# A change to a kernel

A Trainium2 kernel in raw Bass. Each change is traced through the code before it is run; then its result is given, and at the end why.

## The inputs

From the reference program:

~~~python
D_MODEL = 1024
BATCH = 1
SEQ = 1024
DEPTH = 1
DEC_BATCH = 8
DEC_SEQ = 4
PAST_LEN = 4096
PAGE_SIZE = 128
N_HEADS = 8
QK_NOPE = 64
QK_ROPE = 32
V_DIM = 64
Q_LORA = 384
KV_LORA = 256
CONV_DIM = 512
CONV_WIDTH = 31
D_FF = 2816
N_MEM = 256
MEM_HEADS = 4
MEM_HEAD_DIM = D_MODEL // MEM_HEADS
ROPE_BASE = 10000.0
EPS = 1e-6
QUERY_BLOCK = 128
NEG_INF = -1e30
ATTN_SCALE = (QK_NOPE + QK_ROPE) ** -0.5
MEM_SCALE = MEM_HEAD_DIM ** -0.5
D_IN = Q_LORA + KV_LORA + QK_ROPE + 2 * CONV_DIM
D_MIX = N_HEADS * V_DIM + CONV_DIM
kernel_name = 'hymba_mla_conformer_macaron_decoder_step'
~~~

The reference program's inputs, by name, type and shape:

~~~text
x_prompt: float32 [1, 1024, 1024]
x_sample: float32 [8, 4, 1024]
mem_prompt: float32 [1, 256, 1024]
cache_kv_latent: float32 [1, 320, 128, 256]
cache_k_rope: float32 [1, 320, 128, 32]
state_conv: float32 [1, 8, 30, 512]
cache_mem_k: float32 [1, 8, 256, 4, 256]
cache_mem_v: float32 [1, 8, 256, 4, 256]
page_table: int32 [8, 32]
ffn1_norm: float32 [1, 1024]
ffn1_w_gate: float32 [1, 1024, 2816]
ffn1_w_up: float32 [1, 1024, 2816]
ffn1_w_down: float32 [1, 2816, 1024]
mix_norm: float32 [1, 1024]
w_in: float32 [1, 1024, 1696]
q_norm: float32 [1, 384]
w_q_up: float32 [1, 384, 768]
kv_norm: float32 [1, 256]
w_k_up: float32 [1, 256, 8, 64]
w_v_up: float32 [1, 256, 8, 64]
conv_w: float32 [1, 31, 512]
conv_b: float32 [1, 512]
conv_ln_g: float32 [1, 512]
conv_ln_b: float32 [1, 512]
w_out: float32 [1, 1024, 1024]
cross_norm: float32 [1, 1024]
mem_norm: float32 [1, 1024]
w_cq: float32 [1, 1024, 1024]
w_mk: float32 [1, 1024, 1024]
w_mv: float32 [1, 1024, 1024]
w_co: float32 [1, 1024, 1024]
ffn2_norm: float32 [1, 1024]
ffn2_w_gate: float32 [1, 1024, 2816]
ffn2_w_up: float32 [1, 1024, 2816]
ffn2_w_down: float32 [1, 2816, 1024]
final_norm: float32 [1024]
~~~

## The kernel

This version passes the check below. Parts that the changes do not touch are left out, as marked.

~~~python
from contextlib import ExitStack
import numpy as np
import concourse.bass as bass
from concourse import mybir
F32 = mybir.dt.float32
F32R = mybir.dt.float32r
I32 = mybir.dt.int32
ALU = mybir.AluOpType
ACT = mybir.ActivationFunctionType
AX_X = mybir.AxisListType.X
P = 128
D_MODEL = 1024
SEQ = 1024
DEC_BATCH = 8
DEC_SEQ = 4
PAST_LEN = 4096
PAGE = 128
N_HEADS = 8
QK_NOPE = 64
QK_ROPE = 32
QK = QK_NOPE + QK_ROPE
V_DIM = 64
Q_LORA = 384
KV_LORA = 256
CONV_DIM = 512
CONV_WIDTH = 31
# ... lines 27 to 35 left out
NS = DEC_BATCH * DEC_SEQ
T = SEQ + NS
NTT = 3
TT = T // NTT
KC = D_MODEL // P
QT = SEQ // P
PAST = CONV_WIDTH - 1
# ... lines 43 to 52 left out
US = PAST + SEQ + DEC_BATCH * (PAST + DEC_SEQ)
U_S0 = PAST + SEQ
# ... lines 55 to 66 left out
G_LNG = 57
G_LNB = 61
N_G = 65
C_IDENT = 0
C_ONES = 128
C_CMASK = 256
C_ROT = 384
C_SEL = C_ROT + P
# ... lines 75 to 79 left out
C_SIN = C_COS + T
# ... lines 81 to 87 left out
    half = QK_ROPE // 2
# ... lines 89 to 108 left out
class Steps:
    def __init__(self, eng, sem):
        self.eng, self.sem, self.base, self.n, self.stack = eng, sem, 0, 0, []
    def mark(self, ins):
        ins.then_inc(self.sem, 1)
        self.n += 1
# ... lines 115 to 123 left out
def hybrid_layer(nc, a, o):
    ctx = ExitStack()
    with ctx:
        base0 = -(-nc.sbuf_base // 32) * 32
        limit = nc.sbuf_usable_end
        def at(name, shape, off, dt=F32):
            size = 4
            for s in shape[1:]:
                size *= s
            assert off + size <= limit, (name, off, size, limit)
            return nc.alloc_sbuf_tensor_at(name, shape, dt, offset=off)
        cur = [base0]
        def put(name, shape, dt=F32):
            off = cur[0]
# ... lines 138 to 142 left out
        x_off = cur[0]
# ... lines 144 to 152 left out
        gains = put("gains", [P, N_G])
        conv_w = put("conv_w", [P, 4, CONV_WIDTH])
        epsc = put("epsc", [P, 1])
# ... lines 156 to 159 left out
        c_s = put("c_s", [P, 2, NS])
        c_snat = put("c_snat", [P, KV_LORA])
        kr_s = put("kr_s", [P, NS])
        rest = cur[0]
        ident = const[:, C_IDENT:C_IDENT + P]
        ones = const[:, C_ONES:C_ONES + P]
        h_hi = at("h_hi", [P, KC, T], rest, F32R)
        h_lo = at("h_lo", [P, KC, T], rest + 4 * KC * T, F32R)
        h_end = rest + 8 * KC * T
        GMAX = max(FF_GROUPS)
        g_hi = at("g_hi", [P, GMAX, T], h_end, F32R)
        g_lo = at("g_lo", [P, GMAX, T], h_end + 4 * GMAX * T, F32R)
        tmp_ffn = h_end + 8 * GMAX * T
        x_in = at("x_in", [P, 2, D_MODEL], h_end)
# ... lines 174 to 183 stand in the diff
        nt_ffn = late_tiles("_ffn", tmp_ffn, tmp_ffn + 24 * TT, tmp_ffn + 36 * TT, tmp_ffn + 48 * TT)
        silu_t = at("silu_t", [P, NTT, TT], tmp_ffn)
        gated = at("gated", [P, NTT, TT], tmp_ffn + 12 * TT)
        z = at("z", [P, 6, T], h_end)
        z_end = h_end + 4 * 6 * T
        o_off = (limit - 4 * 9 * 512) // 32 * 32
# ... lines 190 to 202 stand in the diff
        st_in = at("st_in", [120, 2, CONV_DIM], x_off + 4 * 9 * (KV_LORA + QK_ROPE) + 4096)
# ... lines 204 to 220 stand in the diff
        SLOT = 4 * ROW_KEYS * KV_LORA
        kr_off = rest + SLOT
        c_off = [rest] + [kr_off + 8 * ROW_KEYS * QK_ROPE + n * SLOT for n in range(SLOTS - 1)]
        c_nat = [at("c_nat%d" % n, [P, ROW_KEYS, KV_LORA], off) for n, off in enumerate(c_off)]
        kr_nat = at("kr_nat", [P, 2, ROW_KEYS * QK_ROPE], kr_off)
# ... lines 226 to 274 left out
        ps = ctx.enter_context(nc.psum_tensor("ps", [P, 8, 512], F32))
# ... lines 276 to 289 left out
        def product(pe, out, slot, c0, m, hi, lo, start, stop, first_of_unit=False):
# ... lines 291 to 295 left out
        gains_in_d, pages_in, aux_landed, rows_done = (
            sem(n) for n in ("gains_landed_and_ring", "pages_in_and_ring", "aux_landed", "rows_done"))
# ... lines 298 to 307 left out
            sem(n) for n in ("u_sig", "u_mul", "st_dve", "krot_mm_and_st_pe", "kr_done", "kvt_pe_krs_mm_and_cst_pe", "kvt_act",
                             "cst_act", "ns_done", "k_mm", "k_act", "v_mm", "v_dve"))
        st_pe, krs_mm, cs_mmx = (krot_mm, NTT), (kvt_pe, QT + 1), (kvt_pe, QT + 2)
# ... lines 311 to 313 left out
        x_moved, ropes_in, wq_split = sem("x_kept_and_back"), sem("ropes_in_and_ring"), sem("wq_split")
# ... lines 315 to 338 left out
        steps = Steps(nc.vector, chain)
# ... lines 340 to 362 left out
        sin = const[0:QK_ROPE, C_SIN:C_SIN + T]
        rot4 = const[:, C_ROT:C_ROT + P]
        rot = const[QK_NOPE:QK, C_ROT + QK_NOPE:C_ROT + QK]
        sel = const[QK_NOPE:QK, C_SEL:C_SEL + QK_ROPE]
        sel4 = const[QK_NOPE:QK, C_SEL:C_SEL + P]
        fold = const[:, C_FOLD:C_FOLD + P]
        ident_r = const[QK_NOPE:QK, C_IDENT + QK_NOPE:C_IDENT + QK]
        un_done = sem("un_done")
        uy_f = uy[:, :, :].rearrange("p a b -> p (a b)")
# ... lines 372 to 397 left out
        xo_hi, xo_lo = ([x[:, 0:4, SEQ:T].rearrange("p (h c) n -> p c h n", c=2) for x in pair]
                        for pair in ((h_hi, hx_hi), (h_lo, hx_lo)))
        norm_ends = [0, 0, 0]
# ... lines 401 to 491 stand in the diff
                                                         Norm.s_hi, Norm.s_lo)
            def __init__(self, g0, nt, hi, lo, early=True, split=True):
                self.g0, self.nt, self.rs, self.hi, self.lo, self.early = g0, nt, nt["rs"], hi, lo, early
                self.of, self.ot = norm_ends[:2]
                norm_ends[0] += KC * NTT
                norm_ends[1] += NTT
                if split:
                    self.splits_follow()
# ... lines 500 to 502 left out
            def split_done(self, tt, k=KC - 1):
                return self.s_lo, self.oh + (NTT * k + tt + 1 if self.early else KC * tt + k + 1)
# ... lines 505 to 545 left out
            def sum(self, pe, tt):
                pe.wait_ge(self.s_acc, self.of + NTT * (KC - 1) + tt + 1 if self.of else KC * (tt + 1))
                if tt >= 2:
                    pe.wait_ge(self.s_rt, self.ot + tt - 1)
                pe.matmul(ps[:, 6 + tt % 2, 0:TT], ones, self.nt["acc"][:, tt, :], start=True, stop=True).then_inc(self.s_ms, KC)
# ... lines 551 to 553 left out
            def root(self, act, tt):
                act.wait_ge(self.s_ms, self.of + KC * (tt + 1))
                if tt >= 2:
                    act.wait_ge(self.s_rs, self.ot + tt - 1)
                act.activation(self.nt["rt"][:, tt % 2, :], ps[:, 6 + tt % 2, 0:TT], ACT.Sqrt, bias=epsc[:, 0:1],
                               scale=1.0 / D_MODEL).then_inc(self.s_rt, 1)
# ... lines 560 to 565 left out
            def low(self, dve, tt, k):
                dve.wait_ge(self.s_hi, self.oh + (NTT * k + tt + 1 if self.early else KC * tt + k + 1))
                dve.scalar_tensor_tensor(
                    out=self.lo(k, tt * TT, TT), in0=x_res[:, k, tt * TT:(tt + 1) * TT],
                    scalar=gains[:, self.g0 + k:self.g0 + k + 1], in1=self.hi(k, tt * TT, TT).bitcast(F32),
                    op0=ALU.mult, op1=ALU.subtract).then_inc(self.s_lo, 1)
# ... lines 572 to 596 left out
            def __init__(self, nth, u0, norm, nxt, wg, wu, wd):
                self.u0, self.wg, self.wu, self.wd = u0, wg, wu, wd
                self.oc, self.od, self.nth = nth * self.CHUNKS, nth * self.DOWNS, nth
                self.norm, self.nxt = norm, nxt
# ... lines 601 to 667 left out
            def act(self, act):
                self.norm.roots(act)
                for r in range(FF_ROUNDS):
                    for gi, (c0, n) in enumerate(FF_SIZES):
                        with act.Fori(0, n) as c:
                            chunk = r * FF_SPAN + c0 + c
                            for tt in range(NTT):
                                act.wait_ge(self.gate_scaled, self.oc + NTT * chunk + tt + NTT + 1)
                                act.activation(silu_t[:, tt, :], silu_t[:, tt, :], ACT.Silu).then_inc(self.silu_done, 1)
                            for tt in range(NTT):
                                act.wait_ge(self.mul_done, self.oc + NTT * chunk + tt + NTT + 1)
                                act.activation(g_hi[:, bass.ds(c, 1), tt * TT:(tt + 1) * TT], gated[:, tt:tt + 1, :],
                                               ACT.Copy).then_inc(self.ghi_done, 1)
                for k in range(KC):
                    value = 2 * NTT + self.od + self.DOWNS - NTT * KC + NTT * k
                    if self.nth == 0:
                        self.nxt.taken_up(act, k, self.x_ready, value)
                        continue
                    for tt in range(NTT):
                        act.wait_ge(self.x_ready, value + tt + 1)
                        self.nxt.square(act, k, tt)
                    for tt in range(NTT):
                        x = x_res[:, k, tt * TT:(tt + 1) * TT]
                        act.wait_ge(self.nxt.s_sq, self.nxt.of + NTT * k + tt + 1)
                        act.activation(x, x, ACT.Copy, scale=gains[:, G_FINAL + k:G_FINAL + k + 1]).then_inc(y_gained[0], 1)
# ... lines 693 to 761 left out
        class OutProjection:
            mm_done, taken = sem("linear_mm"), sem("linear_taken")
            BLOCKS = 2 * KC
            def __init__(self, nth, name, u0, nxt, hi, lo):
                self.nxt, self.u0, self.o, self.hi, self.lo = nxt, u0, nth * NTT * self.BLOCKS, hi, lo
                self.w = a[name][0].rearrange("(k p) f -> p k f", p=P)
# ... lines 768 to 809 left out
            def act(self, act):
                for mb in range(KC):
                    self.nxt.taken_up(act, mb, self.taken, self.o + 2 * NTT + NTT * KC + NTT * mb)
# ... lines 813 to 822 left out
        ffn1_n = LateNorm(G_FFN1, nt_ffn, h_high, h_low, early=False)
        mix_n = LateNorm(G_MIX, nt_ffn, h_high, h_low)
# ... lines 825 to 835 stand in the diff
        fin_n = LateNorm(G_FINAL, nt_ffn, None, None, split=False)
        w_co = OutProjection(1, "w_co", U_CO, ffn2_n, hc_high, hc_low)
        ffn2 = FFN(1, U_FFN2, ffn2_n, fin_n, a["ffn2_w_gate"][0], a["ffn2_w_up"][0], a["ffn2_w_down"][0])
        TOK = [(t * P, P) for t in range(QT)] + [(SEQ, NS)]
# ... lines 840 to 842 left out
        def _(sp):
            sp.dma_start(const[:, :], a["const"]).then_inc(const_in, 16)
            for i, (c0, w) in enumerate(TOK):
                if i >= 2:
                    sp.wait_ge(xt_done, 2 * (i - 1))
                src = a["x_prompt"][0, c0:c0 + w, :] if i < QT else a["x_sample"].rearrange("b t d -> (b t) d")
# ... lines 849 to 866 left out
            for m, cols in enumerate([0, P, 2 * P, 3 * P, 4 * P, KR0]):
                sp.wait_ge(w_split, U_WIN + m - 1)
                sp.dma_start(dst[m % 2], wr[:, :, cols:cols + P]).then_inc(w_landed[m % 2], 16)
                if m == 1:
                    sp.wait_ge(*ffn1.done())
                    sp.dma_start(x_keep, x_res[:, :, :].rearrange("p k t -> p (k t)")).then_inc(x_moved, 16)
            with sp.Fori(0, 4) as j:
# ... lines 874 to 896 stand in the diff
            sp.wait_ge(cs_stored, 16 * CS_DMAS)
            sp.wait_ge(ropes_in, 16 * N_HEADS)
            for r in range(2):
                sp.wait_ge(rope_done, NTT * (r + 1))
                for n in range(4):
                    sp.dma_start(q_all[QK_NOPE:QK, 4 * r + n, :], qr_raw[n * QK_ROPE:(n + 1) * QK_ROPE, r, :]).then_inc(ropes_in, 16)
            sp.wait_ge(v_mm, QT)
            sp.dma_start(wk_raw, a["w_k_up"][0].rearrange("(k p) h d -> p k (h d)", p=P)).then_inc(aux_landed, 16)
            sp.wait_ge(ql_mm, 3)
            sp.dma_start(mem_in[:, :, :], a["mem_prompt"][0].rearrange("(t p) d -> p t d", p=P)).then_inc(aux_landed, 16)
# ... lines 907 to 937 left out
            def ring_load(g):
                b, c = g // 4, g % 4
                src = a["cache_mem_k" if c < 2 else "cache_mem_v"][0, b].rearrange("(t p) h d -> t p (h d)", p=P)[c % 2]
# ... lines 941 to 968 left out
        def _(pool):
# ... lines 970 to 977 left out
            def low_part(m, s, w=1024):
                pool.wait_ge(w_hi_done, 2 * m + s + 1)
                pool.tensor_tensor(w_lo[:, s, 0:w], w_raw[:, s, 0:w], w_hi[:, s, 0:w].bitcast(F32),
                                   ALU.subtract).then_inc(w_split, 1)
            pool.wait_ge(const_in, 16)
            split(0, 0, True)
            split(0, 1, True)
# ... lines 985 to 993 stand in the diff
                pool.wait_ge(wq_landed[k % 2], WQ_LANDED[k % 2] + 16 * (k // 2 + 1))
                raw = raw.rearrange("p (h c) -> p h c", c=QK)
                parts = [(raw[:, :, c0:c1], *(x[:, k, N_HEADS * c0:N_HEADS * c1].rearrange("p (h c) -> p h c", h=N_HEADS)
                                             for x in (wq_hi, wq_lo))) for c0, c1 in ((0, QK_NOPE), (QK_NOPE, QK))]
                for src, hi, _ in parts:
                    pool.tensor_copy(hi, src).then_inc(wq_split, 1)
                for n, (src, hi, lo) in enumerate(parts):
                    pool.wait_ge(wq_split, 4 * k + n + 1)
                    pool.tensor_tensor(lo, src, hi.bitcast(F32), ALU.subtract).then_inc(wq_split, 1)
# ... lines 1003 to 1028 left out
        def _(pe):
# ... lines 1030 to 1048 left out
            def in_unit(m, s):
                pe.wait_ge(w_split, U_WIN + 2 * m + s + 1)
                for tt in range(NTT):
                    pe.wait_ge(z_dve, NTT * (2 * m + s) + tt + 1)
                    for k in range(KC):
                        mm = mix_n.product(pe, ps[:, NTT * s + tt, 0:TT], s, k, tt)
                    mm.then_inc(z_mm, 1)
            for s in range(2):
                in_unit(0, s)
                mix_n.sums_after(pe, s)
            with pe.Fori(1, 3) as m:
# ... lines 1060 to 1066 stand in the diff
                        if s == 0:
                            pe.wait_ge(z_dve, 8 * NTT - 4 + 4 * j + (1, 2, 4)[tt])
                        else:
                            pe.wait_ge(gate_rs, NTT * j + tt + 1)
                        for k in range(KC):
# ... lines 1072 to 1111 stand in the diff
                for k in range(2):
                    mm = product(pe, ps[:, i % 4, :], 0, k * 512 + (i // 2) * P, P,
# ... lines 1114 to 1121 stand in the diff
                for k in range(2):
                    hi, lo = (x[:, k, t * P:(t + 1) * P] for x in (ckv_hi, ckv_lo))
                    w = [x[:, 1, k * 512:(k + 1) * 512] for x in (w_hi, w_lo)]
                    mm = pe.matmul(ps[:, 4 + t % 2, :], hi, w[0], start=(k == 0), stop=False)
# ... lines 1126 to 1130 left out
            pe.wait_ge(*q_n.split_all())
            pe.wait_ge(k_act, 2 * N_HEADS)
            pe.wait_ge(v_dve, QT)
            pe.wait_ge(cs_act, 2)
            pe.wait_ge(wq_split, 12)
            def q_group(i):
                rope, n, tt = QG[i]
# ... lines 1138 to 1144 stand in the diff
                    pe.matmul(out, w[0], hi, start=(k == 0), stop=False)
                    pe.matmul(out, w[0], lo, start=False, stop=False)
                    mm = pe.matmul(out, w[1], hi, start=False, stop=(k == 2))
# ... lines 1148 to 1181 left out
            def values(i):
                t, hs = SETS[i]
                half, first, _ = half_of(i)
# ... lines 1185 to 1545 left out
        def _(act):
            for i, (c0, w) in enumerate(TOK):
                act.wait_ge(xt_done, 2 * i + 1)
                act.activation(x_res[:, 0:4, c0:c0 + w],
                               ps[:, 2 * (i % 2), :].rearrange("p (k n) -> p k n", k=4)[:, :, 0:w],
                               ACT.Copy).then_inc(xt_act, 1)
# ... lines 1552 to 1558 left out
                for k in range(KC):
                    ffn1_n.high(act, tt, k)
# ... lines 1561 to 1588 stand in the diff
                          a["state_conv"][0, :, DEC_SEQ:PAST, :].rearrange("b w c -> b (w c)")).then_inc(cs_stored, 16)
# ... lines 1590 to 1603 stand in the diff
                if rope:
                    act.activation(qr_raw[:, n, cols], ps[:, i % 6, 0:TT], ACT.Copy, scale=ATTN_SCALE).then_inc(q_ev, 1)
                    continue
                if n == 0 and tt == 0:
                    act.wait_ge(kv_stored, 16 * 4)
                    act.wait_ge(cs_stored, 16 * CS_DMAS)
                    act.wait_ge(st_dve, 8)
                    act.wait_ge(ropes_in, 16 * N_HEADS)
# ... lines 1612 to 1614 left out
            def exps(i):
# ... lines 1616 to 1619 left out
                for g in range(len(SETS[i][1])):
                    act.activation(p_t[:, i % 3, g * n:(g + 1) * n], set_scores(i)[:, g, :], ACT.Exp,
                                   bias=neg_max(i)[:, g:g + 1], scale=1.0).then_inc(exp_done, 1)
# ... lines 1623 to 1644 left out
            def d_exp(b, d):
# ... lines 1646 to 1649 left out
                if d < 2:
                    rows, out, src = P, p_soft[:, d * 512:(d + 1) * 512], ps[:, 4 + d, :]
                else:
                    rows, out, src = NS, p_soft[0:NS, 1024:1024 + NS], s_new[:, b, :]
# ... lines 1654 to 1820 left out
        def _(dve):
# ... lines 1822 to 1843 left out
            rs = mix_n.rs
            steps.mark(dve.memset(uy[:, 1:5, 0:PAST], 0.0))
            def z_scaled(m, s, tt):
                dve.wait_ge(z_mm, 2 * NTT * m + NTT * s + tt + 1)
                dve.tensor_tensor(z[:, bass.ds(2 * m + s, 1), tt * TT:(tt + 1) * TT], ps[:, NTT * s + tt:NTT * s + tt + 1, 0:TT],
                                  rs[:, tt:tt + 1, :], ALU.mult).then_inc(z_dve, 1)
# ... lines 1850 to 1854 left out
                    z_scaled(0, s, tt)
            with dve.Fori(1, 3) as m:
# ... lines 1857 to 1875 stand in the diff
                    dve.tensor_tensor(sig_t[:, tt, :], ps[:, NTT + tt, 0:TT], rs[:, tt, :], ALU.mult).then_inc(gate_rs, 1)
# ... lines 1877 to 1912 stand in the diff
            dve.tensor_scalar(rows[:, :], pages[:, :], float(ROWS), const[:, C_ROW:C_ROW + 1], ALU.mult,
                              ALU.add).then_inc(rows_done, 1)
# ... lines 1915 to 2226 left out
def kernel(**inputs):
# ... lines 2228 to 2236 left out
    a["const"] = nc.dram_tensor("in_const", (P, N_C), F32, kind="ExternalInput").ap()
# ... lines 2238 to 2241 left out
~~~

## The check

Each version is built for the chip and then run in the instruction-level simulator with its race detector on. The run must end, and the outputs must be finite and agree with the reference within bounds. A version can fail by a data race, a semaphore race, a deadlock, NaN or inf, wrong values, a read of memory that it has not written, or a refusal by the build. The simulator fills memory that was never written with NaN and refuses most reads of bytes that still belong to an earlier tile. The race detector takes semaphore waits and drains, with what follows from them, as order. Queue order serves between TensorE's matmuls and transposes, except in the row-tile case below; on another engine it does not order a compute instruction's write after an earlier compute instruction's read, whatever the distance. It also counts as data races, when nothing orders them, two engines on one PSUM bank and 32-partition quadrant, reads included; two matmuls from different row tiles of one tiling mode into one bank and quadrant; and two Pool instructions in which different Q7 cores both read or both write the same 16 partitions, the cores being counted from each operand's start partition. A wait on an engine's compute instruction covers its earlier compute instructions. Most reads of SBUF or PSUM bytes last written under another tensor's name are refused, padding included.

## Change 1, to the kernel above

~~~diff
--- before.py
+++ after.py
@@ -174,10 +174,6 @@
         vrows = at("vrows", [N_G, P], h_end + 8192)
         cwrows = at("cwrows", [CONV_WIDTH, CONV_DIM], h_end + 8192 + 512)
         y_out = at("y_out", [P, QT + 1, D_MODEL], rest)
-        def norm_tiles(tag, off):
-            sz = 4 * TT
-            return dict(sq=at("sq" + tag, [P, 4, TT], off), xn=at("xn" + tag, [P, 4, TT], off + 4 * sz),
-                        rt=at("rt" + tag, [P, 2, TT], off + 8 * sz), rs=at("rs" + tag, [P, 2, TT], off + 10 * sz))
         def late_tiles(tag, squares, factors, sums, roots):
             return dict(sq=at("sq" + tag, [P, NTT, TT], squares), rs=at("rs" + tag, [P, NTT, TT], factors),
                         acc=at("acc" + tag, [P, NTT, TT], sums), rt=at("rt" + tag, [P, 2, TT], roots))
@@ -190,13 +186,16 @@
         uy_off = o_off - 4 * 5 * US
         uy_off = uy_off // 32 * 32
         o_nat = at("o_nat", [P, QT + 1, N_HEADS * V_DIM], o_off)
-        nt_mix = norm_tiles("_mix", o_off)
+        nt_mix = dict(sq=at("sq_mix", [P, 3, TT], uy_off), rt=at("rt_mix", [P, 2, TT], o_off + 32 * TT), rs=at("rs_mix", [P, 2, TT], o_off + 40 * TT))
         uy = at("uy", [P, 5, US], uy_off)
         assert z_end <= uy_off, (z_end, uy_off)
+        XS = x_off + 4 * 9 * (KV_LORA + QK_ROPE) + 8704 + 4 * T
         cq_hi = at("cq_hi", [P, 3, T], rest, F32R)
-        cq_lo = at("cq_lo", [P, 3, T], rest + 12 * T, F32R)
-        ckv_hi = at("ckv_hi", [P, 2, T], rest + 24 * T, F32R)
-        ckv_lo = at("ckv_lo", [P, 2, T], rest + 32 * T, F32R)
+        cq_lo0 = at("cq_lo0", [P, T], rest + 12 * T, F32R)
+        cq_lo12 = at("cq_lo12", [P, 2, T], h_end + 4 * T, F32R)
+        ckv_hi = at("ckv_hi", [P, 2, T], XS, F32R)
+        ckv_lo = at("ckv_lo", [P, 2, T], h_end + 12 * T, F32R)
+        assert XS + 8 * T <= x_off + 4 * KC * T
         kv_stage = at("kv_stage", [P, QT + 1, KV_LORA], x_off)
         kr_stage = at("kr_stage", [P, QT + 1, QK_ROPE], x_off + 4 * 9 * KV_LORA)
         u_stage = at("u_stage", [NS, 2, CONV_DIM], x_off + 4 * 9 * (KV_LORA + QK_ROPE))
@@ -204,17 +203,19 @@
         u_new = at("u_new", [P, 4, NS], x_off + 4 * 9 * (KV_LORA + QK_ROPE) + 8192)
         kr_f = at("kr_f", [P, T], x_off + 4 * 9 * (KV_LORA + QK_ROPE) + 8704)
         q_all = at("q_all", [QK, N_HEADS, T], x_off)
-        v_all = at("v_all", [P, QT, N_HEADS, V_DIM + 1], rest + 40 * T)
-        v_end = rest + 40 * T + 4 * QT * N_HEADS * (V_DIM + 1)
+        v_all = at("v_all", [P, QT, N_HEADS, V_DIM + 1], rest + 20480)
+        v_end = rest + 20480 + 4 * QT * N_HEADS * (V_DIM + 1)
         k_all = at("k_all", [QK, N_HEADS, SEQ], v_end)
         assert v_end + 4 * N_HEADS * SEQ <= uy_off, (v_end, uy_off)
         wq_hi = at("wq_hi", [P, 3, N_HEADS * QK], o_off, F32R)
         wq_lo = at("wq_lo", [P, 3, N_HEADS * QK], o_off + 12 * N_HEADS * QK, F32R)
-        qr_raw = at("qr_raw", [P, 2, T], rest + 24 * T)
-        qr_rot = at("qr_rot", [P, 2, TT], rest + 32 * T)
-        p_t = at("p_t", [P, 3, SEQ], rest + 20480)
-        pt_t = at("pt_t", [P, 2, SEQ], rest + 32768)
-        assert 32768 + 8 * SEQ <= 40 * T
+        k_end = v_end + 4 * N_HEADS * SEQ
+        assert 16 * T <= 20480 and k_end <= h_end + 4 * T
+        qr_raw = at("qr_raw", [P, 2, T], h_end + 12 * T)
+        qr_rot = at("qr_rot", [P, 2, TT], h_end + 20 * T)
+        p_t = at("p_t", [P, 3, SEQ], -(-k_end // 32) * 32)
+        pt_t = at("pt_t", [P, 2, SEQ], -(-k_end // 32) * 32 + 12 * SEQ)
+        assert -(-k_end // 32) * 32 + 20 * SEQ <= uy_off and h_end + 20 * T + 8 * TT <= uy_off
         sig_t = at("sig_t", [P, NTT, TT], o_off)
         rope_t = at("rope_t", [P, TT], o_off + 12 * 4 * TT)
         assert 13 * 4 * TT <= 4 * 9 * 512
@@ -401,91 +402,68 @@
         class Norm:
             s_sq, s_ms, s_rt, s_rs, s_xn, s_hi, s_lo = (
                 sem("norm_" + s) for s in ("squares", "sums", "roots", "recips", "scaled", "hi", "lo"))
-            def __init__(self, n, width, g0, tiles, nt, src, hi=None, lo=None, inplace=None, ready=(), pool_low=False):
-                self.pool_low = pool_low
+            def __init__(self, n, width, g0, tiles, nt, src, hi, lo, by_plane, second):
+                self.second = second
                 self.n, self.width, self.g0, self.tiles, self.nt = n, width, g0, tiles, nt
-                self.src, self.hi, self.lo, self.inplace, self.ready = src, hi, lo, inplace, ready
+                self.src, self.hi, self.lo = src, hi, lo
                 self.of, self.ot, self.oh = norm_ends
                 norm_ends[0] += n * len(tiles)
                 norm_ends[1] += len(tiles)
-                norm_ends[2] += n * len(tiles) if hi else 0
-            def split_done(self, tt):
-                return self.s_lo, self.oh + (tt + 1) * self.n
+                norm_ends[2] += n * len(tiles)
+                self.split_order = ([(tt, k) for k in range(n) for tt in range(NTT)] if by_plane else
+                                    [(tt, k) for tt in range(NTT) for k in range(n)])
             def scaled_all(self):
                 return self.s_xn, self.of + self.n * len(self.tiles)
+            def split_planes(self, k):
+                return self.s_lo, self.oh + max(i for i, (_, kk) in enumerate(self.split_order) if kk <= k) + 1
             def split_all(self):
-                return self.split_done(len(self.tiles) - 1)
-            def xn(self, k, tt):
-                c0, w = self.tiles[tt]
-                if self.inplace:
-                    return self.inplace(k, c0, w)
-                return self.nt["xn"][:, (tt * self.n + k) % 4, 0:w]
+                return self.s_lo, self.oh + len(self.split_order)
             def squares(self, act, tt):
                 c0, w = self.tiles[tt]
                 for k in range(self.n):
+                    i = self.of + tt * self.n + k
+                    sq = tt * self.n + k
+                    if sq >= 3 or self.second:
+                        act.wait_ge(self.s_ms, max(i - 2, self.of))
+                    act.activation(self.nt["sq"][:, sq % 3, 0:w], self.src(k, c0, w), ACT.Square).then_inc(self.s_sq, 1)
+            def root(self, act, tt):
+                act.wait_ge(self.s_ms, self.of + (tt + 1) * self.n)
+                if tt >= 2 or self.second:
+                    act.wait_ge(self.s_rs, self.ot + max(tt - 1, 0))
+                w = self.tiles[tt][1]
+                act.activation(self.nt["rt"][:, tt % 2, 0:w], ps[:, 6 + tt % 2, 0:w], ACT.Sqrt,
+                               bias=epsc[:, 0:1], scale=1.0 / self.width).then_inc(self.s_rt, 1)
+            def highs(self, act):
+                for tt, k in self.split_order:
+                    c0, w = self.tiles[tt]
+                    act.wait_ge(self.s_xn, self.of + tt * self.n + k + 1)
+                    act.activation(self.hi(k, c0, w), self.src(k, c0, w), ACT.Copy).then_inc(self.s_hi, 1)
+            def sum(self, pe, tt):
+                w = self.tiles[tt][1]
+                if tt >= 2:
+                    pe.wait_ge(self.s_rt, self.ot + tt - 1)
+                for k in range(self.n):
                     i = tt * self.n + k
-                    if i >= 4:
-                        act.wait_ge(self.s_ms, self.of + i - 3)
-                    act.activation(self.nt["sq"][:, i % 4, 0:w], self.src(k, c0, w), ACT.Square).then_inc(self.s_sq, 1)
-            def act(self, act):
-                for s, v in self.ready:
-                    act.wait_ge(s, v)
-                self.squares(act, 0)
+                    pe.wait_ge(self.s_sq, self.of + i + 1)
+                    pe.matmul(ps[:, 6 + tt % 2, 0:w], ones, self.nt["sq"][:, i % 3, 0:w],
+                              start=(k == 0), stop=(k == self.n - 1)).then_inc(self.s_ms, 1)
+            def lows(self, pool):
+                for i, (tt, k) in enumerate(self.split_order):
+                    c0, w = self.tiles[tt]
+                    pool.wait_ge(self.s_hi, self.oh + i + 1)
+                    pool.tensor_tensor(self.lo(k, c0, w), self.src(k, c0, w), self.hi(k, c0, w).bitcast(F32),
+                                       ALU.subtract).then_inc(self.s_lo, 1)
+            def scale(self, dve):
                 for tt, (c0, w) in enumerate(self.tiles):
-                    act.wait_ge(self.s_ms, self.of + (tt + 1) * self.n)
-                    if tt >= 2:
-                        act.wait_ge(self.s_rs, self.ot + tt - 1)
-                    act.activation(self.nt["rt"][:, tt % 2, 0:w], ps[:, 6 + tt % 2, 0:w], ACT.Sqrt,
-                                   bias=epsc[:, 0:1], scale=1.0 / self.width).then_inc(self.s_rt, 1)
-                    if tt + 1 < len(self.tiles):
-                        self.squares(act, tt + 1)
-                    if self.hi:
-                        for k in range(self.n):
-                            act.wait_ge(self.s_xn, self.of + tt * self.n + k + 1)
-                            act.activation(self.hi(k, c0, w), self.xn(k, tt), ACT.Copy).then_inc(self.s_hi, 1)
-            def pe(self, pe):
-                for tt, (c0, w) in enumerate(self.tiles):
-                    if tt >= 2:
-                        pe.wait_ge(self.s_rt, self.ot + tt - 1)
-                    for k in range(self.n):
-                        i = tt * self.n + k
-                        pe.wait_ge(self.s_sq, self.of + i + 1)
-                        pe.matmul(ps[:, 6 + tt % 2, 0:w], ones, self.nt["sq"][:, i % 4, 0:w],
-                                  start=(k == 0), stop=(k == self.n - 1)).then_inc(self.s_ms, 1)
-            def low(self, eng, i):
-                tt, k = i // self.n, i % self.n
-                c0, w = self.tiles[tt]
-                eng.wait_ge(self.s_hi, self.oh + i + 1)
-                eng.tensor_tensor(self.lo(k, c0, w), self.xn(k, tt), self.hi(k, c0, w).bitcast(F32),
-                                  ALU.subtract).then_inc(self.s_lo, 1)
-            def pool(self, pool):
-                for i in range(len(self.tiles) * self.n):
-                    self.low(pool, i)
-            def dve(self, dve):
-                for s, v in self.ready:
-                    dve.wait_ge(s, v)
-                def low(i):
-                    self.low(dve, i)
-                for tt, (c0, w) in enumerate(self.tiles):
-                    if tt >= 2:
-                        dve.wait_ge(self.s_xn, self.of + (tt - 1) * self.n)
+                    if tt >= 2 or self.second:
+                        dve.wait_ge(self.s_xn, self.of + max(tt - 1, 0) * self.n)
                     dve.wait_ge(self.s_rt, self.ot + tt + 1)
                     dve.reciprocal(self.nt["rs"][:, tt % 2, 0:w], self.nt["rt"][:, tt % 2, 0:w]).then_inc(self.s_rs, 1)
                     dve.wait_ge(self.s_rs, self.ot + tt + 1)
                     for k in range(self.n):
-                        i = tt * self.n + k
-                        if self.hi and not self.pool_low and i >= 4:
-                            dve.wait_ge(self.s_lo, self.oh + i - 3)
-                        dve.scalar_tensor_tensor(
-                            out=self.xn(k, tt), in0=self.src(k, c0, w), scalar=gains[:, self.g0 + k:self.g0 + k + 1],
-                            in1=self.nt["rs"][:, tt % 2, 0:w], op0=ALU.mult, op1=ALU.mult).then_inc(self.s_xn, 1)
-                        if self.hi and not self.pool_low and i >= 2:
-                            low(i - 2)
-                if self.hi and not self.pool_low:
-                    total = len(self.tiles) * self.n
-                    low(total - 2)
-                    low(total - 1)
-                    dve.wait_ge(*self.split_all())
+                        y = self.src(k, c0, w)
+                        dve.scalar_tensor_tensor(out=y, in0=y, scalar=gains[:, self.g0 + k:self.g0 + k + 1],
+                                                 in1=self.nt["rs"][:, tt % 2, 0:w], op0=ALU.mult, op1=ALU.mult).then_inc(self.s_xn, 1)
         TILES = [(t * TT, TT) for t in range(NTT)]
         class LateNorm:
             s_sq, s_ms, s_rt, s_rs, s_acc, s_hi, s_lo = (Norm.s_sq, Norm.s_ms, Norm.s_rt, Norm.s_rs, Norm.s_xn,
@@ -825,11 +803,11 @@
         ffn1 = FFN(0, 0, ffn1_n, mix_n, a["ffn1_w_gate"][0], a["ffn1_w_up"][0], a["ffn1_w_down"][0])
         z_dve, z_mm, gate_rs = sem("z_dve"), sem("z_mm"), sem("conv_gate_scaled")
         kv_n = Norm(2, KV_LORA, G_KV, TILES, nt_mix, lambda k, c0, w: z[:, 3 + k, c0:c0 + w],
-                    lambda k, c0, w: ckv_hi[:, k, c0:c0 + w], lambda k, c0, w: ckv_lo[:, k, c0:c0 + w],
-                    inplace=lambda k, c0, w: z[:, 3 + k, c0:c0 + w], pool_low=True)
+                    lambda k, c0, w: ckv_hi[:, k, c0:c0 + w], lambda k, c0, w: ckv_lo[:, k, c0:c0 + w], False, False)
+        def cq_low(k, c0, w):
+            return cq_lo12[:, k - 1, c0:c0 + w] if k else cq_lo0[:, c0:c0 + w]
         q_n = Norm(3, Q_LORA, G_Q, TILES, nt_mix, lambda k, c0, w: z[:, k, c0:c0 + w],
-                   lambda k, c0, w: cq_hi[:, k, c0:c0 + w], lambda k, c0, w: cq_lo[:, k, c0:c0 + w],
-                   inplace=lambda k, c0, w: z[:, k, c0:c0 + w], pool_low=True)
+                   lambda k, c0, w: cq_hi[:, k, c0:c0 + w], cq_low, True, True)
         cross_n = LateNorm(G_CROSS, nt_cross, hc_high, hc_low)
         w_out = OutProjection(0, "w_out", U_OUT, cross_n, h_high, h_low)
         ffn2_n = LateNorm(G_FFN2, nt_ffn, h_high, h_low)
@@ -874,23 +852,21 @@
                 for s in range(2):
                     sp.wait_ge(w_split, U_WIN + 6 + 2 * j + s - 1)
                     sp.dma_start(dst[s], wr[:, :, bass.ds(j * P + A0 + s * CONV_DIM, P)]).then_inc(w_landed[s], 16)
+            sp.wait_ge(x_moved, 16)
+            sp.dma_start(st_in[:, :, :], a["state_conv"][0].rearrange("(a b) w c -> (b w) a c", a=2)).then_inc(aux_landed, 16)
             for s, name in enumerate(("w_k_up", "w_v_up")):
                 sp.wait_ge(w_split, U_KV + s - 1)
                 sp.dma_start(w_raw[:, s, :].rearrange("p (k f) -> p k f", k=2),
                              a[name][0].rearrange("(k p) h d -> p k (h d)", p=P)).then_inc(w_landed[s], 16)
-            sp.wait_ge(z_mm, 14 * NTT)
-            sp.wait_ge(x_moved, 16)
-            sp.dma_start(st_in[:, :, :], a["state_conv"][0].rearrange("(a b) w c -> (b w) a c", a=2)).then_inc(aux_landed, 16)
             for k in range(3):
                 if k < 2:
                     sp.wait_ge(w_split, U_KV + k + 1)
                 else:
                     sp.wait_ge(wq_split, 4)
                 sp.dma_start(w_raw[:, k % 2, 0:N_HEADS * QK], a["w_q_up"][0, k * P:(k + 1) * P, :]).then_inc(wq_landed[k % 2], 16)
+            sp.wait_ge(z_mm, 14 * NTT)
             sp.wait_ge(kr_done, NTT)
-            sp.wait_ge(ns_done, 3)
-            sp.wait_ge(kvt_act, 2 * (QT + 1))
-            sp.wait_ge(*q_n.split_all())
+            sp.wait_ge(*q_n.split_planes(0))
             for h in range(N_HEADS):
                 sp.dma_start(k_all[QK_NOPE:QK, h, :], kr_f[QK_NOPE:QK, 0:SEQ]).then_inc(ropes_in, 16)
             sp.wait_ge(kv_stored, 16 * 4)
@@ -985,9 +961,11 @@
             with pool.Fori(1, U_KV // 2) as m:
                 split(m, 0)
                 split(m, 1)
+            pool.wait_ge(kvt_pe, QT + 1)
+            pool.wait_ge(ns_done, 1)
+            kv_n.lows(pool)
             split(U_KV // 2, 0)
-            kv_n.pool(pool)
-            q_n.pool(pool)
+            q_n.lows(pool)
             split(U_KV // 2, 1)
             for k in range(3):
                 raw = w_raw[:, k % 2, 0:N_HEADS * QK]
@@ -1060,7 +1038,56 @@
                 for s in range(2):
                     in_unit(m, s)
             pe.wait_ge(z_dve, 8 * NTT)
-            with pe.Fori(0, 4) as j:
+            def keys_turned_rope(tt):
+                c0, w = TILES[tt]
+                if tt >= 2:
+                    pe.wait_ge(kr_done, tt - 1)
+                pe.matmul(ps[0:QK_ROPE, 6 + tt % 2, 0:w], rot, z[QK_NOPE:QK, 5, c0:c0 + w], start=True, stop=True).then_inc(krot_mm, 1)
+            def kv_turned(i):
+                c0, w = TOK[i]
+                if i == 0:
+                    pe.wait_ge(q_n.s_rt, q_n.ot + NTT)
+                    pe.wait_ge(*kv_n.scaled_all())
+                if i >= 2:
+                    pe.wait_ge(kvt_act, 2 * (i - 1))
+                for k in range(2):
+                    pe.transpose(ps[0:w, 6 + i % 2, k * P:(k + 1) * P], z[:, 3 + k, c0:c0 + w], ident)
+                pe.transpose(ps[0:w, 6 + i % 2, 256:256 + QK_ROPE], kr_f[QK_NOPE:QK, c0:c0 + w], ident_r).then_inc(kvt_pe, 1)
+            def state_turned(half):
+                pe.wait_ge(kvt_act, 2 * (QT + 1))
+                pe.wait_ge(aux_landed, 16)
+                if half:
+                    pe.wait_ge(ns_done, 3)
+                for k in range(4):
+                    mm = pe.transpose(ps[:, 6 + half, k * 120:(k + 1) * 120], st_in[:, half, k * P:(k + 1) * P],
+                                      ident[0:120, 0:120])
+                mm.then_inc(st_pe[0], 1)
+            def between(n):
+                if n == 0:
+                    keys_turned_rope(0)
+                    keys_turned_rope(1)
+                elif n == 2:
+                    keys_turned_rope(2)
+                elif n == 4:
+                    pe.wait_ge(kr_done, NTT)
+                    kv_n.sum(pe, 0)
+                    kv_n.sum(pe, 1)
+                elif n == 5:
+                    kv_n.sum(pe, 2)
+                elif n == 7:
+                    pe.wait_ge(kv_n.s_rt, kv_n.ot + NTT)
+                    q_n.sum(pe, 0)
+                    q_n.sum(pe, 1)
+                elif n == 8:
+                    q_n.sum(pe, 2)
+                elif 12 <= n <= 12 + QT:
+                    kv_turned(n - 12)
+                elif n == 21:
+                    pe.wait_ge(kvt_act, 2 * QT)
+                    pe.matmul(ps[0:QK_ROPE, 7, 0:NS], sel, kr_f[QK_NOPE:QK, SEQ:T], start=True, stop=True).then_inc(krs_mm[0], 1)
+                elif n >= 22:
+                    state_turned(n - 22)
+            for j in range(4):
                 for s in range(2):
                     pe.wait_ge(w_split, U_WIN + 6 + 2 * j + s + 1)
                     for tt in range(NTT):
@@ -1072,40 +1099,11 @@
                             mm = product(pe, ps[:, NTT * s + tt, 0:TT], s, k * P, P, h_hi[:, k, tt * TT:(tt + 1) * TT],
                                          h_lo[:, k, tt * TT:(tt + 1) * TT], k == 0, k == KC - 1, tt == 0 and k == 0)
                         mm.then_inc(z_mm, 1)
-            pe.wait_ge(u_mul, 20)
-            pe.wait_ge(u_sig, 15)
-            for tt, (c0, w) in enumerate(TILES):
-                pe.matmul(ps[0:QK_ROPE, 2 + tt, 0:w], rot, z[QK_NOPE:QK, 5, c0:c0 + w], start=True,
-                          stop=True).then_inc(krot_mm, 1)
-            kv_n.pe(pe)
-            q_n.pe(pe)
-            pe.wait_ge(aux_landed, 16)
-            for half in range(2):
-                for k in range(4):
-                    mm = pe.transpose(ps[:, half, k * 120:(k + 1) * 120], st_in[:, half, k * P:(k + 1) * P],
-                                      ident[0:120, 0:120])
-                mm.then_inc(st_pe[0], 1)
-            pe.wait_ge(st_dve, 8)
-            pe.wait_ge(kr_done, NTT)
-            pe.wait_ge(*kv_n.scaled_all())
-            for i, (c0, w) in enumerate(TOK):
-                if i >= 2:
-                    pe.wait_ge(kvt_act, 2 * (i - 1))
-                for k in range(2):
-                    pe.transpose(ps[0:w, i % 2, k * P:(k + 1) * P], z[:, 3 + k, c0:c0 + w], ident)
-                pe.transpose(ps[0:w, i % 2, 256:256 + QK_ROPE], kr_f[QK_NOPE:QK, c0:c0 + w], ident_r).then_inc(kvt_pe, 1)
-            pe.matmul(ps[0:QK_ROPE, 5, 0:NS], sel, kr_f[QK_NOPE:QK, SEQ:T], start=True, stop=True).then_inc(krs_mm[0], 1)
-            pe.wait_ge(q_n.s_rt, q_n.ot + NTT)
-            for k in range(4):
-                mm = pe.transpose(ps[0:PAST, 6, k * P:(k + 1) * P], uy[:, 1 + k, SEQ:SEQ + PAST], ident)
-            mm.then_inc(cs_mmx[0], 1)
-            pe.wait_ge(un_done, 4)
-            for k in range(4):
-                mm = pe.transpose(ps[0:NS, 7, k * P:(k + 1) * P], u_new[:, k, :], ident)
-            mm.then_inc(cs_mmx[0], 1)
+                        between(6 * j + 3 * s + tt)
+            pe.wait_ge(z_dve, 8 * NTT + 16)
+            pe.wait_ge(gate_rs, 5 * NTT)
             pe.wait_ge(*kv_n.split_all())
             pe.wait_ge(w_split, U_KV + 1)
-            pe.wait_ge(kvt_act, 2 * (QT + 1))
             for i in range(N_HEADS):
                 if i >= 4:
                     pe.wait_ge(k_act, 2 * (i - 3))
@@ -1114,8 +1112,16 @@
                                  ckv_hi[:, k, (i % 2) * 512:(i % 2 + 1) * 512],
                                  ckv_lo[:, k, (i % 2) * 512:(i % 2 + 1) * 512], k == 0, k == 1, i == 0 and k == 0)
                 mm.then_inc(k_mm, 1)
+            pe.wait_ge(u_mul, 20)
+            pe.wait_ge(st_dve, 8)
+            for k in range(4):
+                mm = pe.transpose(ps[0:PAST, 6, k * P:(k + 1) * P], uy[:, 1 + k, SEQ:SEQ + PAST], ident)
+            mm.then_inc(cs_mmx[0], 1)
+            pe.wait_ge(un_done, 4)
+            for k in range(4):
+                mm = pe.transpose(ps[0:NS, 7, k * P:(k + 1) * P], u_new[:, k, :], ident)
+            mm.then_inc(cs_mmx[0], 1)
             pe.wait_ge(w_split, U_KV + 2)
-            pe.wait_ge(ns_done, 3)
             for t in range(QT):
                 if t >= 2:
                     pe.wait_ge(v_dve, t - 1)
@@ -1138,7 +1144,7 @@
                 if i >= 6:
                     pe.wait_ge(q_ev, Q_EV[i - 5])
                 for k in range(3):
-                    hi, lo = (x[:, k, tt * TT:(tt + 1) * TT] for x in (cq_hi, cq_lo))
+                    hi, lo = cq_hi[:, k, tt * TT:(tt + 1) * TT], cq_low(k, tt * TT, TT)
                     c0 = N_HEADS * QK_NOPE + n * P if rope else n * P
                     w = [x[:, k, c0:c0 + P] for x in (wq_hi, wq_lo)]
                     out = ps[:, i % 6, 0:TT]
@@ -1561,28 +1567,56 @@
             ffn1.act(act)
             mix_n.roots(act)
             act.nop().then_inc(u_sig, NTT)
-            with act.Fori(0, 4) as j:
+            def sigmoids(j):
                 for tt in range(NTT):
                     act.wait_ge(gate_rs, NTT * j + tt + NTT + 1)
                     act.activation(sig_t[:, tt, :], sig_t[:, tt, :], ACT.Sigmoid).then_inc(u_sig, 1)
-            act.wait_ge(u_mul, 20)
+            def kv_taken(i):
+                c0, w = TOK[i]
+                act.wait_ge(kvt_pe, i + 1)
+                act.activation(kv_stage[0:w, i, :], ps[0:w, 6 + i % 2, 0:KV_LORA], ACT.Copy).then_inc(kvt_act, 1)
+                act.activation(kr_stage[0:w, i, :], ps[0:w, 6 + i % 2, 256:256 + QK_ROPE], ACT.Copy).then_inc(kvt_act, 1)
             act.wait_ge(z_dve, 8 * NTT)
-            kv_n.act(act)
-            q_n.act(act)
+            kv_n.squares(act, 0)
+            kv_n.squares(act, 1)
+            kv_n.root(act, 0)
+            kv_n.squares(act, 2)
+            kv_n.root(act, 1)
+            sigmoids(0)
+            kv_n.root(act, 2)
+            q_n.squares(act, 0)
+            q_n.squares(act, 1)
+            q_n.root(act, 0)
+            q_n.squares(act, 2)
+            q_n.root(act, 1)
+            sigmoids(1)
+            q_n.root(act, 2)
             act.wait_ge(x_moved, 16)
-            for i, (c0, w) in enumerate(TOK):
-                act.wait_ge(kvt_pe, i + 1)
-                act.activation(kv_stage[0:w, i, :], ps[0:w, i % 2, 0:KV_LORA], ACT.Copy).then_inc(kvt_act, 1)
-                act.activation(kr_stage[0:w, i, :], ps[0:w, i % 2, 256:256 + QK_ROPE], ACT.Copy).then_inc(kvt_act, 1)
-            act.wait_ge(cs_mmx[0], cs_mmx[1] + 1)
-            act.activation(u_stage[0:PAST, 0, :], ps[0:PAST, 6, :], ACT.Copy).then_inc(cs_act, 1)
-            act.wait_ge(cs_mmx[0], cs_mmx[1] + 2)
-            act.activation(u_stage[0:NS, 1, :], ps[0:NS, 7, :], ACT.Copy).then_inc(cs_act, 1)
+            kv_n.highs(act)
+            for i in range(5):
+                kv_taken(i)
+            sigmoids(2)
+            for i in range(5, QT + 1):
+                kv_taken(i)
+            sigmoids(3)
             act.wait_ge(kvt_act, 2 * (QT + 1))
             act.dma_start(o[2][0, 0].rearrange("(t p) c -> p t c", p=P), kv_stage[:, 0:QT, :]).then_inc(kv_stored, 16)
             act.dma_start(o[3][0, 0].rearrange("(t p) c -> p t c", p=P), kr_stage[:, 0:QT, :]).then_inc(kv_stored, 16)
             act.dma_start(o[7][0].rearrange("b t c -> (b t) c"), kv_stage[0:NS, QT, :]).then_inc(kv_stored, 16)
             act.dma_start(o[8][0].rearrange("b t c -> (b t) c"), kr_stage[0:NS, QT, :]).then_inc(kv_stored, 16)
+            act.wait_ge(z_mm, 14 * NTT)
+            q_n.highs(act)
+            for i in range(N_HEADS):
+                if i == N_HEADS - 2:
+                    act.wait_ge(*q_n.split_planes(0))
+                act.wait_ge(k_mm, i + 1)
+                for n in range(2):
+                    act.activation(k_all[0:QK_NOPE, i // 2 * 2 + n, (i % 2) * 512:(i % 2 + 1) * 512],
+                                   ps[n * QK_NOPE:(n + 1) * QK_NOPE, i % 4, :], ACT.Copy).then_inc(k_act, 1)
+            act.wait_ge(cs_mmx[0], cs_mmx[1] + 1)
+            act.activation(u_stage[0:PAST, 0, :], ps[0:PAST, 6, :], ACT.Copy).then_inc(cs_act, 1)
+            act.wait_ge(cs_mmx[0], cs_mmx[1] + 2)
+            act.activation(u_stage[0:NS, 1, :], ps[0:NS, 7, :], ACT.Copy).then_inc(cs_act, 1)
             act.wait_ge(cs_act, 2)
             act.dma_start(o[4][0, 0], u_stage[0:PAST, 0, :]).then_inc(cs_stored, 16)
             act.dma_start(o[9][0, :, 0:PAST - DEC_SEQ, :].rearrange("b w c -> b (w c)"),
@@ -1590,14 +1624,6 @@
             for b in range(DEC_BATCH):
                 act.dma_start(o[9][0, b, PAST - DEC_SEQ:PAST, :],
                               u_stage[b * DEC_SEQ:(b + 1) * DEC_SEQ, 1, :]).then_inc(cs_stored, 16)
-            act.wait_ge(ns_done, 3)
-            act.wait_ge(*q_n.split_all())
-            act.wait_ge(kr_done, NTT)
-            for i in range(N_HEADS):
-                act.wait_ge(k_mm, i + 1)
-                for n in range(2):
-                    act.activation(k_all[0:QK_NOPE, i // 2 * 2 + n, (i % 2) * 512:(i % 2 + 1) * 512],
-                                   ps[n * QK_NOPE:(n + 1) * QK_NOPE, i % 4, :], ACT.Copy).then_inc(k_act, 1)
             for i, (rope, n, tt) in enumerate(QG):
                 cols = slice(tt * TT, (tt + 1) * TT)
                 act.wait_ge(qp_mm, i + 1)
@@ -1857,19 +1883,20 @@
                 for s in range(2):
                     for tt in range(NTT):
                         z_scaled(m, s, tt)
-            with dve.Fori(0, 4) as j:
-                def conv_input(tt):
-                    n = min(TT, SEQ - tt * TT)
-                    parts = [(uy[:, bass.ds(j + 1, 1), PAST + tt * TT:PAST + tt * TT + n], lambda x: x[:, tt:tt + 1, 0:n])]
-                    if n < TT:
-                        parts.append((uy_f[:, bass.ds((j + 1) * US + U_S0, US - U_S0)].rearrange(
-                            "p (b w) -> p b w", b=DEC_BATCH)[:, :, PAST:PAST + DEC_SEQ],
-                            lambda x: x[:, tt, n:TT].rearrange("p (b w) -> p b w", b=DEC_BATCH)))
-                    return parts
+            def conv_input(j, tt):
+                n = min(TT, SEQ - tt * TT)
+                parts = [(uy[:, bass.ds(j + 1, 1), PAST + tt * TT:PAST + tt * TT + n], lambda x: x[:, tt:tt + 1, 0:n])]
+                if n < TT:
+                    parts.append((uy_f[:, bass.ds((j + 1) * US + U_S0, US - U_S0)].rearrange(
+                        "p (b w) -> p b w", b=DEC_BATCH)[:, :, PAST:PAST + DEC_SEQ],
+                        lambda x: x[:, tt, n:TT].rearrange("p (b w) -> p b w", b=DEC_BATCH)))
+                return parts
+            def conv_values(j):
                 for tt in range(NTT):
                     dve.wait_ge(z_mm, 6 * NTT + 2 * NTT * j + tt + 1)
-                    for u, cut in conv_input(tt):
+                    for u, cut in conv_input(j, tt):
                         dve.tensor_tensor(u, cut(ps), cut(rs), ALU.mult).then_inc(z_dve, 1)
+            def conv_gates(j):
                 for tt in range(NTT):
                     dve.wait_ge(z_mm, 6 * NTT + 2 * NTT * j + NTT + tt + 1)
                     dve.wait_ge(u_mul, 4 * j + (1, 2, 4)[tt])
@@ -1877,36 +1904,45 @@
                 dve.wait_ge(z_dve, 8 * NTT + 4 * (j + 1))
                 for tt in range(NTT):
                     dve.wait_ge(u_sig, NTT * j + tt + NTT + 1)
-                    for u, cut in conv_input(tt):
+                    for u, cut in conv_input(j, tt):
                         dve.tensor_tensor(u, u, cut(sig_t), ALU.mult).then_inc(u_mul, 1)
+            conv_values(0)
             dve.wait_ge(x_moved, 16)
             for tt, (c0, w) in enumerate(TILES):
                 dve.wait_ge(krot_mm, tt + 1)
                 if tt:
                     dve.wait_ge(kr_done, tt)
-                steps.mark(dve.tensor_tensor(rope_t[QK_NOPE:QK, 0:w], ps[0:QK_ROPE, 2 + tt, 0:w], sin[:, c0:c0 + w], ALU.mult))
+                steps.mark(dve.tensor_tensor(rope_t[QK_NOPE:QK, 0:w], ps[0:QK_ROPE, 6 + tt % 2, 0:w], sin[:, c0:c0 + w], ALU.mult))
                 x = z[QK_NOPE:QK, 5, c0:c0 + w]
                 steps.mark(dve.tensor_tensor(x, x, cos[:, c0:c0 + w], ALU.mult))
                 steps.wait()
                 dve.tensor_tensor(kr_f[QK_NOPE:QK, c0:c0 + w], x, rope_t[QK_NOPE:QK, 0:w], ALU.add).then_inc(kr_done, 1)
-            kv_n.dve(dve)
-            q_n.dve(dve)
-            for half in range(2):
-                dve.wait_ge(st_pe[0], st_pe[1] + half + 1)
-                for k in range(4):
-                    old = uy[:, 1 + k, U_S0:US].rearrange("p (b w) -> p b w", b=DEC_BATCH)[:, 4 * half:4 * half + 4, 0:PAST]
-                    dve.tensor_copy(old, ps[:, half, k * 120:(k + 1) * 120].rearrange("p (b w) -> p b w", b=4))\
-                       .then_inc(st_dve, 1)
-            dve.wait_ge(u_mul, 20)
-            for k in range(4):
-                new = uy[:, 1 + k, U_S0:US].rearrange("p (b w) -> p b w", b=DEC_BATCH)[:, :, PAST:]
-                dve.tensor_copy(u_new[:, k, :].rearrange("p (b w) -> p b w", b=DEC_BATCH), new).then_inc(un_done, 1)
+            conv_gates(0)
+            kv_n.scale(dve)
+            conv_values(1)
+            conv_gates(1)
+            q_n.scale(dve)
+            conv_values(2)
+            conv_gates(2)
+            conv_values(3)
             dve.wait_ge(*kv_n.scaled_all())
             dve.tensor_copy(c_s[:, :, :], z[:, 3:5, SEQ:T]).then_inc(ns_done, 1)
             dve.wait_ge(kvt_act, 2 * (QT + 1))
             dve.tensor_copy(c_snat[0:NS, :], kv_stage[0:NS, QT, :]).then_inc(ns_done, 1)
             dve.wait_ge(krs_mm[0], krs_mm[1] + 1)
             dve.tensor_copy(kr_s[0:QK_ROPE, :], ps[0:QK_ROPE, 5, 0:NS]).then_inc(ns_done, 1)
+            conv_gates(3)
+            for half in range(2):
+                dve.wait_ge(st_pe[0], st_pe[1] + half + 1)
+                for k in range(4):
+                    old = uy[:, 1 + k, U_S0:US].rearrange("p (b w) -> p b w", b=DEC_BATCH)[:, 4 * half:4 * half + 4, 0:PAST]
+                    dve.tensor_copy(old, ps[:, 6 + half, k * 120:(k + 1) * 120].rearrange("p (b w) -> p b w", b=4))\
+                       .then_inc(st_dve, 1)
+            dve.wait_ge(u_mul, 20)
+            for k in range(4):
+                new = uy[:, 1 + k, U_S0:US].rearrange("p (b w) -> p b w", b=DEC_BATCH)[:, :, PAST:]
+                dve.tensor_copy(u_new[:, k, :].rearrange("p (b w) -> p b w", b=DEC_BATCH), new).then_inc(un_done, 1)
+            dve.wait_ge(z_mm, 14 * NTT)
             steps.mark(dve.memset(v_all[:, :, :, V_DIM:V_DIM + 1], 1.0))
             dve.wait_ge(pages_in, 16 * HALF_PAGES)
             dve.wait_ge(const_in, 16)
~~~

### Trace

1. The diff, in order:
- Layout: `norm_tiles` is removed. `sq_mix` goes to `uy_off`, rt/rs to `o_off+32*TT` and `+40*TT`. `cq_lo` splits into `cq_lo0` and `cq_lo12`. `ckv_hi` goes to `XS`, `ckv_lo` to `h_end+12*T`. v_all, k_all, qr_*, p_t and pt_t move.
- `Norm` is split into squares/root/highs/sum/lows/scale, with sq ring 3, in-place scaling and banks 6/7.
- kv_n and q_n take new arguments. SP loads st_in earlier. Pool runs kv lows before `split(U_KV // 2, 0)`.
- PE: the j loop is unrolled with `between(n)`, which places krot, sums, kv turns, krs and state turns in banks 6/7. The cs transposes follow the k products.
- q_group reads `cq_low`.
- ACT: norms, sigmoids and kv evacuations are interleaved.
- DVE: conv_values/conv_gates are interleaved; krot is read from 6/7, state from 6+half; the kr_s copy stays in the text as context.

2. Layout. rt ends at o_off+40TT, rs ends at o_off+48TT where rope_t starts, and sig_t ends at o_off+12TT, so these are disjoint. `sq_mix` needs 12*352 = 4224 bytes of uy plane 0, which holds 4*US = 4*(30+1024+272) = 5304. The memset and conv writes touch planes 1 to 4 only. Disjoint.

3. Does `ckv_lo` overwrite live data? h_end+12T is z plane 3, so low k lands exactly on its own source z[3+k]. Other readers outside the norm's own steps are the kv transposes and the c_s copy. Pool waits `kvt_pe, QT + 1` and `ns_done, 1`, which covers both. `cq_lo12` likewise lies on z planes 1 and 2, its own sources. `cq_hi` and `cq_lo0` lie in h_hi; ACT waits `z_mm, 14 * NTT` before `q_n.highs`, and lows follow s_hi. `ckv_hi` starts after kr_f in the x region and its first write follows `x_moved`. Closed.

4. k_all can reach into z plane 0 (limit h_end+4T). ACT waits `q_n.split_planes(0)` at i = 6, and SP waits the same before the rope rows. By plane, plane 0 is the first three splits, so the value is oh+3. The v_all memset waits z_mm 42. Ordered.

5. Deadlock run, j = 0. n=0 issues krot 0 and 1; n=2 waits kr_done 1. DVE's conv_values(0) needs z_mm up to tt=2, incremented before between(2), then DVE serves krot 0. n=4 waits kr_done 3 and runs kv sums 0, 1. ACT square 3 waits s_ms of+1, given by sum(0). n=5 needs squares(2), issued before sigmoids(0). sigmoids(0) needs conv_gates(0), whose z_mm are all issued by n=5. Progress.

6. Middle. n=7 waits all kv roots; root(2) follows sigmoids(0), and its s_rs comes from kv scale tt=0. q squares 0 waits s_ms = q_n.of, all kv sums. n=8 waits the first q root. sigmoids(1) needs gates of j=1 (n=9..11), which PE reaches. n=12 waits q root 2, which needs recip 0 from `q_n.scale`, after conv_gates(1). Progress. kv_turned(5) at n=17 waits kvt_act 8, given by kv_taken(3); kv_turned(6) at n=18 waits 10, given by kv_taken(4), before sigmoids(2). kv_turned(7) waits 12, after sigmoids(2), whose z_mm came at n=17. n=20 and n=21 wait 14 and 16. No cycle.

7. Last trips. n=21 is j=3, s=1, tt=0: `pe.matmul(ps[0:QK_ROPE, 7, 0:NS], sel, ...)` after kvt_act 16, which frees bank 7 from kv_turned(7). n=22 puts state half 0 in bank 6 after kvt_act 18. n=23 waits `ns_done, 3` before state half 1 goes to bank 7. DVE's three ns_done copies need kvt_act 18 and krs_mm at QT+2 = 10, both met. That ends without deadlock.

8. Is the krs result read where it was written? The matmul now writes bank 7. DVE still runs `dve.tensor_copy(kr_s[0:QK_ROPE, :], ps[0:QK_ROPE, 5, 0:NS])`. Bank 5 is `NTT * s + tt` with s=1, tt=2: the third gate tile. So the copy takes conv gate numbers, not the selected rope keys.

9. Is that bank-5 read ordered against PE? DVE starts it after krs_mm, raised at n=21. PE then does tt=1 into bank 4, state_turned(0), and tt=2 into bank 5. The waits before tt=2 are `gate_rs, NTT*j + tt + 1` = 12, met by conv_gates(2), plus kvt_act 18 and aux_landed. None names ns_done. `ns_done, 3` is waited only inside between(23), after the bank-5 products. In the other direction, DVE's copy waits for no z_mm of n=23. So PE writes of bank 5, all quadrants, and a DVE read of bank 5, quadrant 0, are unordered. Two engines on one bank × quadrant is the collision the Trainium skill's PSUM page describes: an error notification, with colliding readers mostly getting wrong data.

10. Could an earlier wait hide it? Before the change a full set of waits (`gate_rs` through `u_sig, 15`, `u_mul, 20`) stood ahead of the krs matmul and no gate product remained. Those are gone from before n=21. Bank 5 holds written data, so this is not an unwritten read.

11. Remaining places: bank 6 for state 0 follows kvt_act 18; the cs transposes in 6/7 follow `st_dve, 8`; k products in banks 0 to 3 follow z_dve 40 and gate_rs 15. These hold.

12. Weighing: the unordered bank-5 pair exists on every schedule and comes during the run, before the wrong kr_s could reach an output comparison. The expected first report is a data race on PSUM bank 5; wrong decode values would be the second symptom.

Verdict before the run: it fails with a data race (chance of passing: 3 in 100).

### Result

The version failed with a data race.

~~~text
PsumBankConflict: PSUM bank conflict (core 0): PE WRITE(ps) and the earlier DVE READ(ps) both use PSUM bank 5, partitions 0-31, and nothing orders them: the earlier instruction is DVE instruction #566 and engine PE is only synchronized with DVE instructions through #555.
Prior Instruction I-14504 : DVE TensorCopy wait:S[kvt_pe_krs_mm_and_cst_pe]>=10 out=[dt.float32@kr_s_62_set:[[32, 32], [1, 32]]] in=[dt.float32@ps_set+2560:[[4096, 32], [1, 32]]]  update:S[ns_done]++1
Current Instruction I-3906 :  PE Matmult wait:S[conv_gate_scaled]>=12 out=[dt.float32@ps_set+2560:[[4096, 128], [1, 352]]] in=[dt.float32r@h_hi_63_set+704:[[8448, 128], [1, 352]], dt.float32r@w_hi_51_set+1024:[[2048, 128], [1, 128]]] start_tensor_calc=True stop_tensor_calc=False tile_size=(128, 128) tile_position=(0, 0) 
~~~

## Trying a fix

Steps 8 and 9 found it: DVE #566 copies `kr_s` from bank 5 (`ps_set+2560`), while PE writes gate tile 5 after `conv_gate_scaled` 12. The copy must read bank 7. Also mended: Pool's `wq_hi` overlays `sig_t` without the dropped `u_mul, 20` order.

~~~diff
--- before.py
+++ after.py
@@ -968,4 +968,5 @@
             q_n.lows(pool)
             split(U_KV // 2, 1)
+            pool.wait_ge(u_mul, 20)
             for k in range(3):
                 raw = w_raw[:, k % 2, 0:N_HEADS * QK]
@@ -1931,5 +1932,5 @@
             dve.tensor_copy(c_snat[0:NS, :], kv_stage[0:NS, QT, :]).then_inc(ns_done, 1)
             dve.wait_ge(krs_mm[0], krs_mm[1] + 1)
-            dve.tensor_copy(kr_s[0:QK_ROPE, :], ps[0:QK_ROPE, 5, 0:NS]).then_inc(ns_done, 1)
+            dve.tensor_copy(kr_s[0:QK_ROPE, :], ps[0:QK_ROPE, 7, 0:NS]).then_inc(ns_done, 1)
             conv_gates(3)
             for half in range(2):
~~~

The copy follows `krs_mm` and reads what that matmul wrote; PE reuses bank 7 only after `ns_done, 3`, while its gate products stay in banks 3 to 5. The Pool wait adds no cycle: `conv_gates(3)` needs products and sigmoids that precede the query weight split. The remaining risk is a second race hidden by the first, perhaps over the overlaid tiles whose left-out offsets cannot be checked. Chance of passing: 85 in 100.

The patched version failed with a data race.

~~~text
RaceCondition: Single-core race (core 0)
READ(uy_82) without proper synchronization with prior op WRITE(uy_82) which is DVE instruction #574, but this READ is only synchronized with DVE instructions through #573.
Prior Instruction I-14524 : DVE TensorCopy wait:S[krot_mm_and_st_pe]>=4 out=[dt.float32@uy_82_set+2380:[[6630, 128], [34, 4], [1, 30]]] in=[dt.float32@ps_set+3072:[[4096, 128], [1, 120]]]  update:S[st_dve]++1
Current Instruction I-14543 : DVE TensorScalarPtr out=[dt.float32@uy_82_set:[[6630, 128], [1, 1296]]] in=[dt.float32@uy_82_set+1326:[[6630, 128], [1, 1296]], dt.float32@conv_w_55_set:[[124, 128], [1, 1]], dt.float32@gains_54_set+53:[[65, 128], [1, 1]]] op0=AluOpType.mult reverse0=False op1=AluOpType.add reverse1=False apply_transpose=False is_tensor_scalar_addr=False is_scalar_tensor_tensor=False is_tensor_tensor_scan=False negate_second_output=False  update:S[conv_steps]++1
~~~

### A second try, on top of the first

The bank 5 report is gone; a fault it hid now shows. DVE #574 is the first state copy: its offset 2380 is 1326 + 1054, plane 1 at `U_S0`, and its wait of 4 is `NTT + 1`. The convolution instruction I-14543 reads 1296 elements from 1326, which include those columns, yet DVE is only synchronized through #573, likely by `u_mul, 20`. Before the change these copies preceded the wait for `kvt_act` 18, and PE waited `st_dve, 8` before its kv turns, so that wait carried them. The change moved the state turns behind `kvt_act` 18 and the copies behind `conv_gates(3)`, and no DVE wait names them. A repair can make DVE wait for all eight copies before the convolution; a wait ahead of the `v_all` memset serves all four planes.

~~~diff
--- before.py
+++ after.py
@@ -1944,4 +1944,5 @@
                 new = uy[:, 1 + k, U_S0:US].rearrange("p (b w) -> p b w", b=DEC_BATCH)[:, :, PAST:]
                 dve.tensor_copy(u_new[:, k, :].rearrange("p (b w) -> p b w", b=DEC_BATCH), new).then_inc(un_done, 1)
+            dve.wait_ge(st_dve, 8)
             dve.wait_ge(z_mm, 14 * NTT)
             steps.mark(dve.memset(v_all[:, :, :, V_DIM:V_DIM + 1], 1.0))
~~~

All eight increments of `st_dve` come from DVE instructions issued earlier, so the wait ends once they complete and adds no cycle. It covers both halves of the state columns in planes 1 to 4, which every later convolution step may read. The remaining risk is another order that the old sequence carried, such as PE's transposes of `uy` against later convolution writes in left-out lines. Chance of passing: 83 in 100.

The patched version passed the check.

The run confirms that the version with all three edits passes; the patched version was not run on a chip. The bank 7 read and the `st_dve, 8` wait cure the two reported faults. The Pool wait was never run alone, so its need is not proven. The `v_all` memset now waits for the state copies, and the query weight split waits for the last gate multiplies.

## Why change 1 failed

The rule stands in the check and in the Trainium skill's PSUM page: two engines may use one bank and 32-partition quadrant only when something orders them. Before the change, the product and the copy of the sample rope keys shared bank 5 after all gate products, and PE waited `ns_done, 3` before the value products reused it. A chip is harmed: the copy takes gate data whatever the timing, and an overlap would raise `PSUM_COLLISION`.

The second fault has its own rule. On DVE, queue order does not make written data safe to read, as the Trainium skill's page on VectorE states, so for the check a wait or an explicit drain must cover the producer. The state copies had been covered only through PE's waits, which the new order took out of that chain.

The trace in hindsight. Steps 8 and 9 decided the first failure. Step 10 is partly false: of the waits listed from `gate_rs` on, "Those are gone from before n=21" holds for `u_sig, 15` and `u_mul, 20`; the loop's `gate_rs` waits remain there. Step 2's "conv writes touch planes 1 to 4 only" holds for `conv_values` and `conv_gates`, but not for the convolution: I-14543 writes `uy` from offset 0, which is plane 0 and lies on `sq_mix`. That write is safe for another reason: DVE waits for the roots in `q_n.scale` before it, and the roots follow the sums that read `sq_mix`. The figures 4224 and 5304 bytes, 42, 40 and 15 hold. The failing version stopped at the bank 5 product before `between(23)`, so step 7's "That ends without deadlock" was not shown there; the patched version ran to its end.

The trace left two orders unasked. It never asked what orders the state copies before the convolution reads `uy`, and the second run failed on that. It also did not ask about `wq_hi` at `o_off`, which lies on `sig_t`: `conv_gates(3)` may still read it once `wait_ge(u_mul, 20)` no longer stands before ACT's norms. A race there is likely from the printed lines, but no run lacked only that wait.

To carry over. When a change moves a PSUM scratch product to another bank, check that every reader names the new bank, and that the old bank's next writer waits for any reader left behind. When it moves instructions or waits, list the orders that ran through them, same-engine reads after writes included, and supply each again.
